# Row-tiled prompt scores with PSUM masking in the differential-attention layers, a narrower query buffer, PE warm-keeping matmuls in the RMS step, later constant setup, and a column-tiled head-norm product in the RWKV layer

A Trainium2 kernel in Tile, reviewed for correctness before it was run.

## The reference

~~~python
import math
import jax
import jax.numpy as jnp
from jax import lax
import numpy as np
D_MODEL = 2048
BATCH = 1
SEQ = 256
DEPTH = 4
DEC_BATCH = 1
DEC_SEQ = 64
PAST_LEN = 512
CHUNK = 64
Q_BLOCK = 128
N_MIXERS = 3
NA_LAYERS = (DEPTH + 2) // 3
NB_LAYERS = (DEPTH + 1) // 3
NC_LAYERS = DEPTH // 3
D_MIX = D_MODEL
ROPE_THETA = 10000.0
RMS_EPS = 1e-6
DH_A = 64
H_A = D_MIX // (2 * DH_A)
SUBLN_EPS = 1e-5
HD_B = 128
H_B = D_MIX // HD_B
KV_B = 4
H_IDX = 16
D_IDX = 64
TOPK_MAX = 256
B_SIZES = (H_B * HD_B, KV_B * HD_B, KV_B * HD_B, H_IDX * D_IDX, D_IDX, H_IDX, D_MIX)
B_IN = sum(B_SIZES)
HS_C = 64
H_C = D_MIX // HS_C
R_DECAY = 96
R_ICLR = 96
GN_EPS = 64e-5
kernel_name = 'hybrid_chunk_stream_diffattn_dsa_rwkv7'
def _rmsnorm(x, g, eps=RMS_EPS):
    xf = x.astype(jnp.float32)
    y = xf * lax.rsqrt(jnp.mean(xf * xf, axis=-1, keepdims=True) + eps)
    return (y * g.astype(jnp.float32)).astype(x.dtype)
def _rope(x, pos):
    dh = x.shape[-1]
    half = dh // 2
    inv = jnp.power(ROPE_THETA, -jnp.arange(half, dtype=jnp.float32) * (2.0 / dh))
    ang = pos.astype(jnp.float32)[:, None] * inv[None, :]
    shape = (ang.shape[0],) + (1,) * (x.ndim - 3) + (half,)
    cos = jnp.cos(ang).reshape(shape)
    sin = jnp.sin(ang).reshape(shape)
    xf = x.astype(jnp.float32)
    x1, x2 = xf[..., :half], xf[..., half:]
    return jnp.concatenate([x1 * cos - x2 * sin, x2 * cos + x1 * sin], axis=-1).astype(x.dtype)
def _over_query_blocks(fn, *qs):
    t = qs[0].shape[1]
    if t <= Q_BLOCK or t % Q_BLOCK:
        return fn(*qs)
    nb = t // Q_BLOCK
    blocks = tuple(jnp.moveaxis(a.reshape((a.shape[0], nb, Q_BLOCK) + a.shape[2:]), 1, 0) for a in qs)
    out = lax.map(lambda args: fn(*args), blocks)
    out = jnp.moveaxis(out, 0, 1)
    return out.reshape((out.shape[0], t) + out.shape[3:])
def _diff_attn(h, pos, k_past, v_past, w_in, lam_p, subln_g, lam_init):
    b, t, _ = h.shape
    q, k, v, g = jnp.split(h @ w_in, 4, axis=-1)
    q = _rope(q.reshape(b, t, H_A, 2, DH_A), pos)
    k = _rope(k.reshape(b, t, H_A, 2, DH_A), pos)
    k_rows = k.reshape(b, t, H_A, 2 * DH_A)
    v_rows = v.reshape(b, t, H_A, 2 * DH_A)
    if k_past is None:
        k_all, v_all = k_rows, v_rows
    else:
        k_all = jnp.concatenate([k_past.astype(k_rows.dtype), k_rows], axis=1)
        v_all = jnp.concatenate([v_past.astype(v_rows.dtype), v_rows], axis=1)
    s = k_all.shape[1]
    kpos = jnp.arange(s)
    k_all = k_all.reshape(b, s, H_A, 2, DH_A)
    k1, k2 = k_all[..., 0, :], k_all[..., 1, :]
    lp = lam_p.astype(jnp.float32)
    lam = jnp.exp(jnp.sum(lp[0] * lp[1])) - jnp.exp(jnp.sum(lp[2] * lp[3])) + lam_init
    def core(q1, q2, qp):
        mask = (kpos // CHUNK)[None, :] <= (qp[0] // CHUNK)[:, None]
        def attn_map(qq, kk):
            sc = jnp.einsum('bqhd,bkhd->bhqk', qq.astype(jnp.float32), kk.astype(jnp.float32)) * DH_A ** -0.5
            return jax.nn.softmax(jnp.where(mask, sc, -jnp.inf), axis=-1)
        p = attn_map(q1, k1) - lam * attn_map(q2, k2)
        return jnp.einsum('bhqk,bkhe->bqhe', p, v_all.astype(jnp.float32))
    o = _over_query_blocks(core, q[..., 0, :], q[..., 1, :], pos[None])
    o = o * lax.rsqrt(jnp.mean(o * o, axis=-1, keepdims=True) + SUBLN_EPS) * subln_g.astype(jnp.float32)
    o = (o * (1.0 - lam_init)).reshape(b, t, D_MIX)
    return (o * jax.nn.silu(g.astype(jnp.float32))).astype(h.dtype), k_rows, v_rows
def _dsa_attn(h, pos, k_past, v_past, ki_past, w_in):
    b, t, _ = h.shape
    offs = np.cumsum(B_SIZES)[:-1].tolist()
    q, k, v, qi, ki, wi, g = jnp.split(h @ w_in, offs, axis=-1)
    q = _rope(q.reshape(b, t, H_B, HD_B), pos)
    k_rows = _rope(k.reshape(b, t, KV_B, HD_B), pos)
    v_rows = v.reshape(b, t, KV_B, HD_B)
    qi = _rope(qi.reshape(b, t, H_IDX, D_IDX), pos)
    ki_rows = _rope(ki, pos)
    wi = wi * H_IDX ** -0.5
    if k_past is None:
        k_all, v_all, ki_all = k_rows, v_rows, ki_rows
    else:
        k_all = jnp.concatenate([k_past.astype(k_rows.dtype), k_rows], axis=1)
        v_all = jnp.concatenate([v_past.astype(v_rows.dtype), v_rows], axis=1)
        ki_all = jnp.concatenate([ki_past.astype(ki_rows.dtype), ki_rows], axis=1)
    s = k_all.shape[1]
    kpos = jnp.arange(s)
    n_sel = min(TOPK_MAX, s // 4)
    take = jax.vmap(lambda rows, ix: rows[ix])
    def core(q_, qi_, wi_, qp):
        qp = qp[0]
        tq = q_.shape[1]
        adm = (kpos // CHUNK)[None, :] <= (qp // CHUNK)[:, None]
        logits = jnp.einsum('bqhd,bsd->bqhs', qi_.astype(jnp.float32), ki_all.astype(jnp.float32)) * D_IDX ** -0.5
        score = jnp.einsum('bqh,bqhs->bqs', wi_.astype(jnp.float32), jax.nn.relu(logits))
        score = jnp.where(adm[None], score, -jnp.inf)
        _, idx = lax.top_k(score, n_sel)
        valid = (idx // CHUNK) <= (qp // CHUNK)[None, :, None]
        kg = take(k_all, idx).astype(jnp.float32)
        vg = take(v_all, idx).astype(jnp.float32)
        qg = q_.astype(jnp.float32).reshape(b, tq, KV_B, H_B // KV_B, HD_B)
        sc = jnp.einsum('bqgrd,bqngd->bqgrn', qg, kg) * HD_B ** -0.5
        p = jax.nn.softmax(jnp.where(valid[:, :, None, None, :], sc, -jnp.inf), axis=-1)
        return jnp.einsum('bqgrn,bqngd->bqgrd', p, vg).reshape(b, tq, D_MIX)
    o = _over_query_blocks(core, q, qi, wi, pos[None])
    return (o * jax.nn.silu(g.astype(jnp.float32))).astype(h.dtype), k_rows, v_rows, ki_rows
def _rwkv_scan(r, w, k, v, kk, a, s0):
    def step(st, inp):
        r_t, w_t, k_t, v_t, kk_t, a_t = inp
        sa = jnp.einsum('bhvk,bhk->bhv', st, -kk_t)
        st = st * w_t[:, :, None, :] + sa[..., None] * (kk_t * a_t)[:, :, None, :] + v_t[..., None] * k_t[:, :, None, :]
        return st, jnp.einsum('bhvk,bhk->bhv', st, r_t)
    xs = tuple(jnp.moveaxis(u, 1, 0) for u in (r, w, k, v, kk, a))
    s_new, o = lax.scan(step, s0, xs)
    return jnp.moveaxis(o, 0, 1), s_new
def _rwkv_mix(h, shift0, s0, mu, w_rkvg, w0, w_la, w_lb, a0, a_la, a_lb, k_k, k_a, r_k, ln_w, ln_b):
    b, t, d = h.shape
    hf = h.astype(jnp.float32)
    prev = jnp.concatenate([shift0.astype(jnp.float32)[:, None], hf[:, :-1]], axis=1)
    lerp = hf[None] + (prev - hf)[None] * mu.astype(jnp.float32)[:, None, None, :]
    r, k, v, g = jnp.einsum('nbtd,nde->nbte', lerp[:4], w_rkvg.astype(jnp.float32))
    w_log = -jax.nn.softplus(-(w0 + jnp.tanh(lerp[4] @ w_la) @ w_lb)) - 0.5
    decay = jnp.exp(-jnp.exp(w_log))
    a = jax.nn.sigmoid(a0 + (lerp[5] @ a_la) @ a_lb)
    heads = lambda u: u.reshape(b, t, H_C, HS_C)
    kk = heads(k * k_k)
    kk = kk / jnp.maximum(jnp.sqrt(jnp.sum(kk * kk, axis=-1, keepdims=True)), 1e-12)
    k = k * (1.0 + (a - 1.0) * k_a)
    r_h, k_h, v_h, w_h, a_h = heads(r), heads(k), heads(v), heads(decay), heads(a)
    o, s_new = _rwkv_scan(r_h, w_h, k_h, v_h, kk, a_h, s0.astype(jnp.float32))
    mean = jnp.mean(o, axis=-1, keepdims=True)
    var = jnp.mean(jnp.square(o - mean), axis=-1, keepdims=True)
    o = ((o - mean) * lax.rsqrt(var + GN_EPS)).reshape(b, t, d) * ln_w + ln_b
    bonus = jnp.sum(r_h * k_h * r_k, axis=-1, keepdims=True) * v_h
    o = o + bonus.reshape(b, t, d)
    return (o * jax.nn.silu(g)).astype(h.dtype), s_new, h[:, -1]
def setup_inputs(seed: int = 0) -> dict:
    key = jax.random.key(seed)
    ks = iter(jax.random.split(key, 40))
    f32 = jnp.float32
    d = D_MODEL
    nrm = lambda shape, scale: jax.random.normal(next(ks), shape, f32) * scale
    return {
        'x_prompt': nrm((BATCH, SEQ, d), 1.0),
        'x_sample': nrm((DEC_BATCH, DEC_SEQ, d), 1.0),
        'cache_a_k': nrm((NA_LAYERS, DEC_BATCH, PAST_LEN, H_A, 2 * DH_A), 1.0),
        'cache_a_v': nrm((NA_LAYERS, DEC_BATCH, PAST_LEN, H_A, 2 * DH_A), 1.0),
        'cache_b_k': nrm((NB_LAYERS, DEC_BATCH, PAST_LEN, KV_B, HD_B), 1.0),
        'cache_b_v': nrm((NB_LAYERS, DEC_BATCH, PAST_LEN, KV_B, HD_B), 1.0),
        'cache_b_kidx': nrm((NB_LAYERS, DEC_BATCH, PAST_LEN, D_IDX), 1.0),
        'state_c_wkv': nrm((NC_LAYERS, DEC_BATCH, H_C, HS_C, HS_C), 0.3),
        'state_c_shift': nrm((NC_LAYERS, DEC_BATCH, d), 1.0),
        'norm_g': 1.0 + nrm((DEPTH, d), 0.02),
        'final_g': 1.0 + nrm((d,), 0.02),
        'w_out': nrm((DEPTH, D_MIX, d), D_MIX ** -0.5),
        'a_w_in': nrm((NA_LAYERS, d, 4 * D_MIX), d ** -0.5),
        'a_lam': nrm((NA_LAYERS, 4, DH_A), 0.1),
        'a_subln_g': 1.0 + nrm((NA_LAYERS, 2 * DH_A), 0.02),
        'b_w_in': nrm((NB_LAYERS, d, B_IN), d ** -0.5),
        'c_mu': jax.random.uniform(next(ks), (NC_LAYERS, 6, d), f32),
        'c_w_rkvg': nrm((NC_LAYERS, 4, d, D_MIX), d ** -0.5),
        'c_w0': -1.0 + nrm((NC_LAYERS, D_MIX), 0.3),
        'c_w_la': nrm((NC_LAYERS, d, R_DECAY), d ** -0.5),
        'c_w_lb': nrm((NC_LAYERS, R_DECAY, D_MIX), 0.1 * R_DECAY ** -0.5),
        'c_a0': nrm((NC_LAYERS, D_MIX), 0.1),
        'c_a_la': nrm((NC_LAYERS, d, R_ICLR), d ** -0.5),
        'c_a_lb': nrm((NC_LAYERS, R_ICLR, D_MIX), 0.1 * R_ICLR ** -0.5),
        'c_k_k': 0.85 + nrm((NC_LAYERS, D_MIX), 0.02),
        'c_k_a': 1.0 + nrm((NC_LAYERS, D_MIX), 0.02),
        'c_r_k': nrm((NC_LAYERS, H_C, HS_C), 0.1),
        'c_ln_w': 1.0 + nrm((NC_LAYERS, D_MIX), 0.02),
        'c_ln_b': nrm((NC_LAYERS, D_MIX), 0.02),
    }
def reference(x_prompt, x_sample, cache_a_k, cache_a_v, cache_b_k, cache_b_v, cache_b_kidx, state_c_wkv, state_c_shift, norm_g, final_g, w_out, a_w_in, a_lam, a_subln_g, b_w_in, c_mu, c_w_rkvg, c_w0, c_w_la, c_w_lb, c_a0, c_a_la, c_a_lb, c_k_k, c_k_a, c_r_k, c_ln_w, c_ln_b):
    n_prompt = x_prompt.shape[1]
    past = cache_a_k.shape[2]
    n_new = x_sample.shape[1]
    pos_p = jnp.arange(n_prompt)
    pos_s = past + jnp.arange(n_new)
    xp, xs = x_prompt, x_sample
    a_kp, a_vp, a_ks, a_vs = [], [], [], []
    b_kp, b_vp, b_ip, b_ks, b_vs, b_is = [], [], [], [], [], []
    c_wp, c_hp, c_ws, c_hs = [], [], [], []
    for i in range(DEPTH):
        kind, j = i % N_MIXERS, i // N_MIXERS
        hp = _rmsnorm(xp, norm_g[i])
        hs = _rmsnorm(xs, norm_g[i])
        if kind == 0:
            lam_init = 0.8 - 0.6 * math.exp(-0.3 * i)
            op, kr, vr = _diff_attn(hp, pos_p, None, None, a_w_in[j], a_lam[j], a_subln_g[j], lam_init)
            a_kp.append(kr)
            a_vp.append(vr)
            os_, kr, vr = _diff_attn(hs, pos_s, cache_a_k[j], cache_a_v[j], a_w_in[j], a_lam[j], a_subln_g[j], lam_init)
            a_ks.append(kr)
            a_vs.append(vr)
        elif kind == 1:
            op, kr, vr, ir = _dsa_attn(hp, pos_p, None, None, None, b_w_in[j])
            b_kp.append(kr)
            b_vp.append(vr)
            b_ip.append(ir)
            os_, kr, vr, ir = _dsa_attn(hs, pos_s, cache_b_k[j], cache_b_v[j], cache_b_kidx[j], b_w_in[j])
            b_ks.append(kr)
            b_vs.append(vr)
            b_is.append(ir)
        else:
            cp = (c_mu[j], c_w_rkvg[j], c_w0[j], c_w_la[j], c_w_lb[j], c_a0[j], c_a_la[j], c_a_lb[j], c_k_k[j], c_k_a[j], c_r_k[j], c_ln_w[j], c_ln_b[j])
            bp = xp.shape[0]
            op, sw, sh = _rwkv_mix(hp, jnp.zeros((bp, D_MODEL), hp.dtype), jnp.zeros((bp, H_C, HS_C, HS_C), jnp.float32), *cp)
            c_wp.append(sw)
            c_hp.append(sh)
            os_, sw, sh = _rwkv_mix(hs, state_c_shift[j], state_c_wkv[j], *cp)
            c_ws.append(sw)
            c_hs.append(sh)
        xp = xp + op @ w_out[i]
        xs = xs + os_ @ w_out[i]
    y_prompt = _rmsnorm(xp, final_g)
    y_sample = _rmsnorm(xs, final_g)
    return (y_prompt, y_sample,
            jnp.stack(a_kp), jnp.stack(a_vp), jnp.stack(a_ks), jnp.stack(a_vs),
            jnp.stack(b_kp), jnp.stack(b_vp), jnp.stack(b_ip), jnp.stack(b_ks), jnp.stack(b_vs), jnp.stack(b_is),
            jnp.stack(c_wp), jnp.stack(c_hp), jnp.stack(c_ws), jnp.stack(c_hs))
_first_inputs = setup_inputs
def setup_inputs(seed=0):
    import zlib
    import numpy as np
    out = dict(_first_inputs(seed))
    spreads = {}
    factors = {'final_g': 2.861,
     'c_w_la': 4.422,
     'c_w_lb': 4.502,
     'c_k_k': 8.0,
     'c_ln_w': 6.707,
     'c_ln_b': 6.37}
    for name, (base, spread) in spreads.items():
        noise = np.random.default_rng([zlib.crc32(name.encode()), seed]).standard_normal(out[name].shape)
        drawn = base * np.exp(spread * noise) if base else spread * noise
        out[name] = jnp.asarray(drawn.astype(out[name].dtype))
    for name, factor in factors.items():
        out[name] = (out[name] * factor).astype(out[name].dtype)
    return out
_narrow_inputs = setup_inputs
def setup_inputs(seed=0):
    out = dict(_narrow_inputs(seed))
    wider = {'final_g': 3.22, 'c_k_k': 11.89, 'c_ln_w': 3.32, 'c_ln_b': 3.36}
    for name, times in wider.items():
        mean = out[name].mean()
        out[name] = (mean + times * (out[name] - mean)).astype(out[name].dtype)
    return out
_drawn_inputs = setup_inputs
def setup_inputs(seed=0):
    import zlib
    import numpy as np
    out = dict(_drawn_inputs(seed))
    spreads = {}
    factors = {}
    for name, (base, spread) in spreads.items():
        noise = np.random.default_rng([zlib.crc32(name.encode()), seed]).standard_normal(out[name].shape)
        drawn = base * np.exp(spread * noise) if base else spread * noise
        out[name] = jnp.asarray(drawn.astype(out[name].dtype))
    for name, factor in factors.items():
        out[name] = (out[name] * factor).astype(out[name].dtype)
    return out
~~~

## The kernel before

This version passed the check below.

Parts that the change does not touch are left out, as marked.

~~~python
import math
from contextlib import ExitStack
import numpy as np
import concourse.bass as bass
import concourse.tile as tile
from concourse import mybir
from concourse._compat import with_exitstack
F32 = mybir.dt.float32
F32R = mybir.dt.float32r
AF = mybir.ActivationFunctionType
OP = mybir.AluOpType
AX = mybir.AxisListType
D = 2048
KT = 16
T = 320
NP = 256
CH = 64
PAST = 512
DEPTH = 4
RAW = 3
RING = 5
LEAD = 4
ARENA = 18480
SLACK = 400.0
NEG = -1.0e30
BLOCKS = (0, 128, 192)
# ... lines 27 to 87 left out
class Model:
# ... lines 89 to 98 left out
    def arrays(self, name):
        if name not in self.mem:
            self.mem[name] = (np.zeros((4, self.cols[name])), np.zeros((4, self.cols[name])))
        return self.mem[name]
    def ready(self, op):
        t = 0.0
        lat = 275.0 if op.eng == "PE" else 130.0
# ... lines 106 to 361 left out
class Group:
    def __init__(self, mts, on_start=None, kis=None, weave=None):
        self.mts = mts
        self.weave = weave
        self.outer = len(mts) > 1
        self.on_start = on_start
        self.kis = kis
# ... lines 369 to 372 left out
def hybrid_kernel(ctx: ExitStack, tc: tile.TileContext, a, o, layers=DEPTH):
# ... lines 374 to 376 left out
    PE, V, S, G, Q = [sched.engine(e) for e in ("PE", "V", "S", "G", "Q")]
    cpool = ctx.enter_context(tc.tile_pool(name="consts", bufs=1))
    wpool = ctx.enter_context(tc.tile_pool(name="weights", bufs=1))
    ppool = ctx.enter_context(tc.tile_pool(name="psum", bufs=1, space=bass.MemoryType.PSUM))
    dpool = ctx.enter_context(tc.tile_pool(name="scratch", bufs=1, space=bass.MemoryType.DRAM))
    ctx.enter_context(tc.manual_schedule())
    cst = cpool.tile([128, 640], F32, name="cst")
# ... lines 384 to 387 left out
    blk = cpool.tile([128, 128], F32R, name="blk")
    blk2 = cpool.tile([128, 2], F32, name="blk2")
    bparts = cpool.tile([128, 2 * T], F32R, name="bparts")
    ones = cpool.tile([128, 128], F32, name="ones")
    vec = cpool.tile([128, 306], F32, name="vec")
    lamt = cpool.tile([128, 16], F32, name="lamt")
    cvec = cpool.tile([128, 8, KT], F32, name="cvec")
    sgt = cpool.tile([128, 4], F32, name="sgt")
    mhalf = cpool.tile([128, 8], F32, name="mhalf")
    rtok = cpool.tile([128, 3], F32, name="rtok")
    rstd = cpool.tile([128, T], F32, name="rstd")
    ssum = cpool.tile([128, T], F32, name="ssum")
    smt = cpool.tile([128, 8, 40], F32, name="smt")
    op_a = wpool.tile([128, KT, 2, T], F32R, name="op_a")
    op_b = wpool.tile([128, KT, 2, T], F32R, name="op_b")
    ring = wpool.tile([128, RING, 2, 512], F32R, name="ring")
    raw = wpool.tile([128, RAW, 2048], F32, name="raw")
    arena = wpool.tile([128, ARENA], F32, name="arena")
    psum = ppool.tile([128, 4096], F32, name="psum")
    xd = [a["x"]] + [dpool.tile([KT, 128, T], F32, name=f"xd{i}") for i in range(1, DEPTH)]
    for t in (cst, blk, blk2, bparts, ones, vec, lamt, cvec, sgt, mhalf, rtok, rstd, ssum, smt, op_a, op_b, ring, raw, arena, psum):
        model.cols[t.name] = t.free_size()
    banks = Banks(sched, psum)
    SM = Slots(sched, [smt[:, i, :] for i in range(8)])
# ... lines 412 to 433 left out
    def transposes(dst, src, n=128):
        idn = ident[0:n, 0:n]
        for b, t in enumerate(BLOCKS):
            PE.transpose(dst[:, b * n:b * n + n], src[:, t:t + 128], idn)
    def copy_tokens(dst, src, n=128):
        S.copy(dst[:, 0:3 * n], src[:, 0:3 * n])
    def rope_parts(t1, t2, src, cos, sin, half, rows=128):
        V.tensor_mul(t1[0:rows], src[0:rows, 0:T], cos[0:rows])
        for p in range(0, rows, 2 * half):
            if p:
                yield
            V.tensor_mul(t2[p:p + half], src[p + half:p + 2 * half, 0:T], sin[p + half:p + 2 * half])
            V.tensor_mul(t2[p + half:p + 2 * half], src[p:p + half, 0:T], sin[p:p + half])
    def split(hi, lo, x):
        S.copy(hi, x)
        V.tensor_sub(lo, x, hi.bitcast(F32))
    def by_parts(dst, qh, ql, kh, kl):
        PE.matmul(dst, lhsT=qh, rhs=kh, start=True, stop=False)
        PE.matmul(dst, lhsT=qh, rhs=kl, start=False, stop=False)
        PE.matmul(dst, lhsT=ql, rhs=kh, start=False, stop=True)
    def spare(on, k0, k1):
        return on.t[:, k0:k1].rearrange("p k s t -> p (k s t)")
# ... lines 456 to 472 left out
    def first_loads():
        V.memset(ones, 1.0)
        V.memset(mhalf, -0.5)
        Q.dma_start(vec[:, 0:64], a["vec"][:, 0:64])
# ... lines 477 to 483 left out
        for _ in range(9):
            PE.matmul(psum[:, 3584:3712], lhsT=ones, rhs=ones, start=True, stop=True)
        Q.dma_start(rope_a, a["rope"][0])
        Q.dma_start(ident, a["cst"][:, 0:128])
# ... lines 488 to 495 left out
        yield
    def x_sums():
        for k in range(KT):
            while not next_opnd[0].ready[min(k + 6, KT - 1)]:
                yield
            sq = yield from init_t.get()
            squares(k, xin[:, k], sq.ap)
            if k == KT - 1:
                yield from finish_rstd(0, sq.ap)
            sq.rel()
            yield
    def constants():
        V.tensor_copy(blk, blkt)
        V.tensor_copy(blk2, blkt[:, 0:128:64])
        V.tensor_scalar(cvec[:, 0], vec[:, V_W0:V_W0 + KT], 0.5, None, op0=OP.mult)
        V.tensor_scalar(cvec[:, 1], vec[:, V_A0:V_A0 + KT], 0.5, None, op0=OP.mult)
        V.tensor_scalar(cvec[:, 2], vec[:, V_KA:V_KA + KT], 0.5, None, op0=OP.mult)
        V.tensor_scalar(cvec[:, 3], vec[:, V_KA:V_KA + KT], -0.5, 1.0, op0=OP.mult, op1=OP.add)
        V.tensor_scalar(cvec[:, 4], vec[:, V_LW:V_LW + KT], 0.5, None, op0=OP.mult)
        V.tensor_scalar(cvec[:, 5], vec[:, V_LB:V_LB + KT], 0.5, None, op0=OP.mult)
        V.tensor_scalar(cvec[:, 6], vec[:, V_RK:V_RK + KT], 0.5, None, op0=OP.mult)
        n, m = V_NORM + 32, V_MU + 32
        V.tensor_mul(cvec[:, 7, 8:16], vec[:, n:n + FAST], vec[:, m:m + FAST])
        V.tensor_sub(cvec[:, 7, 0:8], vec[:, n:n + FAST], cvec[:, 7, 8:16])
        for j, i in ((0, 0), (1, 3)):
# ... lines 521 to 524 left out
            V.tensor_mul(lr[:, 1], lr[:, 2], lr[:, 3])
            V.tensor_reduce(lamt[:, 4 * j:4 * j + 2], pr, axis=AX.X, op=OP.add)
            S.activation(lamt[:, 4 * j + 2:4 * j + 4], lamt[:, 4 * j:4 * j + 2], AF.Exp)
            V.tensor_sub(lamt[:, 8 + j:9 + j], lamt[:, 4 * j + 3:4 * j + 4], lamt[:, 4 * j + 2:4 * j + 3])
            V.tensor_scalar(lamt[:, 8 + j:9 + j], lamt[:, 8 + j:9 + j], -lam_init(i), None, op0=OP.add)
        yield
    next_opnd = {}
    def squares(k, x, sq):
        S.activation(sq, x, AF.Square)
        if k == 0:
            G.tensor_copy(ssum, sq)
        elif k < KT - 1:
            G.tensor_add(ssum, ssum, sq)
    def residual_ready(k, x, li, sq):
        squares(k, x, sq)
        as_operand(k, x, li)
    def as_operand(k, x, li):
        on = next_opnd.get(li)
        if on is not None:
            g = vcol(V_NORM, 16 * li + k)
            S.activation(on.hi(k), x, AF.Copy, scale=g)
            V.scalar_tensor_tensor(on.lo(k), x, g, on.hi(k).bitcast(F32), op0=OP.mult, op1=OP.subtract)
            on.mark(k)
    def finish_rstd(li, sq):
        bk = yield from banks.one()
        sm = yield from SM.get()
        for b, t in enumerate(BLOCKS):
            for i, x in enumerate((ssum, sq)):
                PE.matmul(bk.ap[:, b:b + 1], lhsT=x[:, t:t + 128], rhs=ones[:, 0:1], start=i == 0, stop=i == 1)
        V.tensor_scalar(sm.ap[:, 0:3], bk.ap[:, 0:3], 1.0 / D, 1e-6, op0=OP.mult, op1=OP.add)
        bk.rel()
        G.tensor_tensor(rtok, sm.ap[:, 0:3], mhalf[:, 0:3], op=OP.pow)
        sm.rel()
        yield
        bk = yield from banks.one()
        for b, t in enumerate(BLOCKS):
            PE.transpose(bk.ap[:, t:t + 128], rtok[:, b:b + 1].to_broadcast([128, 128]), ident)
        if li == 2:
            f = factors
            V.tensor_copy(f[:, 0:T], bk.ap[:, 0:T])
            bk.rel()
            S.copy(f[:, T + 1:2 * T], f[:, 0:T - 1])
            S.copy(f[:, T:2 * T:NP], ones[:, 0:2])
            flags["factors"] = True
            S.copy(rstd, f[:, 0:T])
        else:
            V.tensor_copy(rstd, bk.ap[:, 0:T])
            bk.rel()
        flags["rstd", li] = True
    FAST = 8
    mixed_at = [(46 if m < 4 else 8) * T + 2 * T * m for m in range(FAST)]
    def mixed(m):
        return arena[:, mixed_at[m]:mixed_at[m] + 2 * T]
    factors = arena[:, ARENA - 2 * T:ARENA]
    def out_groups(li, opo, prev):
# ... lines 580 to 582 left out
        tt = lay.slots(8, T)
        yall = lay.ap(KT * T).rearrange("p (k t) -> p k t", t=T) if li == layers - 1 else None
        def cb(m):
            def gen(acc):
                xn, sq = yield from tt.get(2)
                yield from wait(("xo", li, m))
                xo = flags["xo", li, m]
# ... lines 590 to 592 left out
                if m:
                    yield from wait(("sum", li, m - 1))
                if li < layers - 1:
                    Q.dma_start(xd[li + 1][m], xn.ap)
                    residual_ready(m, xn.ap, li + 1, sq.ap)
                    flags["sum", li, m] = True
                    if li == 1 and m < FAST:
                        uw = mixed(m)
                        S.activation(uw[:, 0:T], xn.ap, AF.Copy, scale=cvec[:, 7, m:m + 1])
                        S.activation(uw[:, T + 1:2 * T], xn.ap[:, 0:T - 1], AF.Copy, scale=cvec[:, 7, 8 + m:9 + m])
                        G.memset(uw[:, T:T + 1], 0.0)
                        S.activation(uw[:, T + NP:T + NP + 1], vcol(V_SH, m), AF.Copy, scale=vcol(V_MU, 32 + m))
                        flags["uw", m] = True
                else:
                    squares(m, xn.ap, sq.ap)
                    flags["sum", li, m] = True
                    if m < KT - 1:
                        S.activation(yall[:, m], xn.ap, AF.Copy, scale=vcol(V_FIN, m))
                    else:
                        V.tensor_scalar(yall[:, m], xn.ap, vcol(V_FIN, m), None, op0=OP.mult)
                        spawn(st, ending(sq.ap, yall))
                    flags["y", m] = True
                xn.rel()
                if m == KT - 1 and li < layers - 1:
                    yield
                    yield from finish_rstd(li + 1, sq.ap)
                sq.rel()
            return gen
        w = a["w_out"][li]
# ... lines 622 to 629 left out
        return ([Group(mts[0:(6 if li == 2 else 4)], on_start=lambda: spawn(st, prefetch()))] + [Group([x]) for x in mts[(6 if li == 2 else 4):]]
                + [close], st)
    def ending(sq, yall):
        yield from finish_rstd(layers, sq)
        yield from wait(*[("y", i) for i in range(KT)])
        for k0, k1 in ((0, 4), (4, 8), (8, 11), (11, 14), (14, 16)):
# ... lines 636 to 638 left out
    def silu_parts(zs, ths, acc):
        V.tensor_mul(zs, acc[:, 0:T], rstd)
        S.activation(ths, zs, AF.Tanh, scale=0.5)
    yr_d = dpool.tile([KT * 5, 128, 160], F32, name="yr_d")
    y_d = yr_d.rearrange("i (e s) t -> (i e) s t", e=2)
    def layer_a(j, li, opn, opo, prev):
        st = Stage(prev)
        lay = Layout()
        tab = lay.ap(2 * T)
        cos, sin = tab[:, 0:T], tab[:, T:2 * T]
        TT = lay.slots(8, T)
        KR = lay.slots(2, T)
        QBD = lay.slots(2, 640)
        SG = lay.slots(4, T)
        VTOK = lay.slots(2, 384)
        CK = lay.slots(1, 512)
        CKT = lay.slots(2, 512)
        CV = lay.slots(2, 512)
        PP = lay.slots(4, 384)
        PS = lay.slots(2, 640)
        PT = lay.slots(2, 384)
        PTS = lay.slots(2, 640)
        OT = lay.slots(1, 384)
        pb = lay.slots(1, 128).take()
        none = PS.free[0]
        w = a["a_w_in"][j]
        lam = lamt[:, 8 + j:9 + j]
        HALF = (slice(0, 64), slice(64, 128))
        SC_OFF = (0, 64, 192, 512)
        rooms = [(13, spare(opo, 13, 16)), (10, spare(opo, 10, 13))]
        NPARTS = 14
        class Room:
            def __init__(self, last, ap):
                self.last = last
                self.hi, self.lo = ap[:, 0:832], ap[:, 832:1664]
                self.q = Slots(sched, [ap[:, 1664:1920]])
                self.uses = 2
            def rel(self):
                sched.do(self.back)
            def back(self):
                self.uses -= 1
                if not self.uses:
                    self.uses = 2
                    free_rooms.append(self)
        free_rooms = [Room(*x) for x in rooms]
        def room(h):
            while sched.cur.queue or not [x for x in free_rooms if x.last >= h]:
                yield
            x = min((x for x in free_rooms if x.last >= h), key=lambda x: x.last)
            free_rooms.remove(x)
            return x
        def prep():
            for q in QBD.free:
                v = q.rearrange("p (c t) -> p c t", t=128)
                G.memset(v[0:64, :, 64:128], 0.0)
                G.memset(v[64:128, :, 0:64], 0.0)
            for p in PP.free:
                G.memset(p[0:64, 64:128], 0.0)
                G.memset(p[0:64, 320:384], 0.0)
            for p in PS.free:
                G.memset(p[:, 0:64], 0.0)
            for p in OT.free:
                G.memset(p[64:128, 256:384], 0.0)
            if li:
                Q.dma_start(tab, a["rope"][0])
            yield from wait(("rstd", li))
            V.tensor_mul(cos, cos, rstd)
            V.tensor_mul(sin, sin, rstd)
            flags["tab", li] = True
        def cache(h):
            def gen():
                ck = yield from (CK if h < NPARTS else CKT).get()
                Q.dma_start(ck.ap, a["cache_a_k"][j, h])
                cv = yield from CV.get()
                Q.dma_start(cv.ap, a["cache_a_v"][j, h])
                ckt = ck
                if h < NPARTS:
                    ckt = yield from room(h)
                    split(ckt.hi[:, 320:832], ckt.lo[:, 320:832], ck.ap)
                    ck.rel()
                flags["ck", li, h] = ckt
                flags["cv", li, h] = cv
                if h < NPARTS:
                    yield from wait(("k", li, h))
                    split(ckt.hi[:, 0:320], ckt.lo[:, 0:320], flags["k", li, h].ap)
                    flags["parts", li, h] = True
            return gen()
        def on_k(h):
            def gen(acc):
                yield from wait(("tab", li))
                t1, t2 = yield from TT.get(2)
                yield from rope_parts(t1.ap, t2.ap, acc.ap, cos, sin, 32)
                acc.rel()
                yield
                kr = yield from KR.get()
                V.tensor_add(kr.ap, t1.ap, t2.ap)
                t1.rel()
                t2.rel()
                flags["k", li, h] = kr
                Q.dma_start(o["new_a_k"][j, h], kr.ap)
                flags["kdone", li, h] = True
            return gen
# ... lines 741 to 753 left out
                copy_tokens(vt.ap, bk.ap)
                bk.rel()
                flags["v", li, h] = vt
            return gen
        def on_q(h):
            def gen(acc):
                yield from wait(("tab", li))
                t1, t2 = yield from TT.get(2)
                yield from rope_parts(t1.ap, t2.ap, acc.ap, cos, sin, 32)
                acc.rel()
                yield
                qb = yield from QBD.get()
                v = qb.ap.rearrange("p (c t) -> p c t", t=128)
                for e in range(2):
                    p = slice(64 * e, 64 * e + 64)
                    V.tensor_add(v[p, :, 64 * e:64 * e + 64], t1.ap[p].rearrange("p (c t) -> p c t", t=64),
                                 t2.ap[p].rearrange("p (c t) -> p c t", t=64))
                t1.rel()
                t2.rel()
                flags["q", li, h] = qb
                yield
                spawn(st, sample(h))
                yield from attend(h)
            return gen
        def on_g(h):
            def gen(acc):
                yield from wait(("tab", li))
                z, th = yield from TT.get(2)
                silu_parts(z.ap, th.ap, acc.ap)
                acc.rel()
                yield
                s = yield from SG.get()
                V.scalar_tensor_tensor(s.ap, th.ap, 1.0, z.ap, op0=OP.add, op1=OP.mult)
                z.rel()
                th.rel()
                flags["g", li, h] = s
            return gen
        def sample(h):
            yield from wait(("k", li, h), ("q", li, h), ("ck", li, h))
            kr, qb, ckt = flags["k", li, h], flags["q", li, h], flags["ck", li, h]
            q = qb.ap[:, 512:640]
            if h < NPARTS:
                yield from wait(("parts", li, h))
                qs = yield from ckt.q.get()
                qh, ql = qs.ap[:, 0:128], qs.ap[:, 128:256]
                split(qh, ql, q)
                sc = yield from banks.two()
                for b in range(2):
                    c = slice(256 + 288 * b, 544 + 288 * b)
                    by_parts(sc.ap[:, 512 * b:512 * b + 288], qh, ql, ckt.hi[:, c], ckt.lo[:, c])
                qs.rel()
            else:
                sc = yield from banks.two()
                PE.matmul(sc.ap[:, 0:64], lhsT=q, rhs=kr.ap[:, 256:320], start=True, stop=True)
                PE.matmul(sc.ap[:, 64:288], lhsT=q, rhs=ckt.ap[:, 0:224], start=True, stop=True)
                PE.matmul(sc.ap[:, 512:800], lhsT=q, rhs=ckt.ap[:, 224:512], start=True, stop=True)
# ... lines 810 to 812 left out
            s = sm.ap
            V.tensor_reduce(s[:, 8:10], in_banks(sc.ap), axis=AX.X, op=OP.max, negate=True)
            V.tensor_scalar(s[:, 1:2], s[:, 8:9], s[:, 9:10], 0.125, op0=OP.min, op1=OP.mult)
            yield
            p, = yield from PS.get(1)
            S.activation(p.ap[:, 64:640].rearrange("p (b c) -> p b c", c=288), in_banks(sc.ap), AF.Exp,
                         bias=s[:, 1:2], scale=0.125, accum_out=s[:, 2:3])
            yield
            for i in range(5):
                PE.transpose(sc.ap[:, i * 128:(i + 1) * 128], p.ap[:, i * 128:(i + 1) * 128], ident)
            p.rel()
            V.reciprocal(s[:, 3:4], s[:, 2:3])
            V.tensor_scalar(s[64:128, 4:5], s[64:128, 3:4], lam[64:128], None, op0=OP.mult)
            pt = yield from PTS.get()
            S.copy(pt.ap, sc.ap[:, 0:640])
            sc.rel()
            flags["pts", li, h] = (pt, sm)
        def attend(h):
            yield from wait(("k", li, h), ("v", li, h))
            kr, qb, vt = flags["k", li, h], flags["q", li, h], flags["v", li, h]
            sc = yield from banks.two()
            for c in range(3 if h < NPARTS else 4):
                n = 64 * (c + 1)
                PE.matmul(sc.ap[:, SC_OFF[c]:SC_OFF[c] + n], lhsT=qb.ap[:, c * 128:(c + 1) * 128],
                          rhs=kr.ap[:, 0:n], start=True, stop=True)
            if h < NPARTS:
                yield from wait(("parts", li, h))
                r = flags["ck", li, h]
                qs = yield from r.q.get()
                qh, ql = qs.ap[:, 0:128], qs.ap[:, 128:256]
                split(qh, ql, qb.ap[:, 384:512])
                by_parts(sc.ap[:, 512:768], qh, ql, r.hi[:, 0:256], r.lo[:, 0:256])
                qs.rel()
                r.rel()
                flags["scored", li, h] = True
            yield
            sm = yield from SM.get()
            for c in range(4):
                V.tensor_reduce(sm.ap[:, c:c + 1], sc.ap[:, SC_OFF[c]:SC_OFF[c] + 64 * (c + 1)], axis=AX.X,
                                op=OP.max, negate=True)
            V.tensor_scalar(sm.ap[:, 4:8], sm.ap[:, 0:4], 0.125, None, op0=OP.mult)
            yield
            s = sm.ap
            p1, p2 = yield from PP.get(2)
            for c in range(4):
                q, n = HALF[c % 2], 64 * (c + 1)
                for e, p in enumerate((p1, p2)):
                    S.activation(p.ap[q, 128 * (c // 2):128 * (c // 2) + n], sc.ap[HALF[e], SC_OFF[c]:SC_OFF[c] + n],
                                 AF.Exp, bias=s[HALF[e], 4 + c:5 + c], scale=0.125,
                                 accum_out=s[q, 8 + 2 * e + c // 2:9 + 2 * e + c // 2])
            sc.rel()
            yield
            V.reciprocal(s[:, 12:16], s[:, 8:12])
            V.scalar_tensor_tensor(s[:, 16:18], s[:, 8:10], lam, s[:, 14:16], op0=OP.mult, op1=OP.mult)
            for b, c in ((0, slice(0, 128)), (1, slice(128, 384))):
                V.scalar_tensor_tensor(p1.ap[:, c], p2.ap[:, c], s[:, 16 + b:17 + b], p1.ap[:, c],
                                       op0=OP.mult, op1=OP.add)
            p2.rel()
            bk = yield from banks.one()
            for i in range(3):
                PE.transpose(bk.ap[:, i * 128:(i + 1) * 128], p1.ap[:, i * 128:(i + 1) * 128], ident)
            p1.rel()
# ... lines 875 to 884 left out
            for i in range(5):
                PE.matmul(ob.ap[:, 256:384], lhsT=pts.ap[:, i * 128:(i + 1) * 128],
                          rhs=cv.ap[:, i * 128 - 128:i * 128] if i else vt.ap[:, 256:384], start=i == 0, stop=i == 4)
            for x in (pt, pts, cv, vt, qb):
                x.rel()
            while ("kdone", li, h) not in flags:
                yield
            kr.rel()
            yield
            ot = yield from OT.get()
            os = ot.ap[0:64, 256:384]
            S.activation(os, ob.ap[64:128, 256:384], AF.Copy, scale=sms.ap[64:128, 4:5])
            G.memset(s[:, 20:23], 1.0)
            G.memset(s[:, 14:15], 1.0)
            V.scalar_tensor_tensor(os, ob.ap[0:64, 256:384], sms.ap[0:64, 3:4], os, op0=OP.mult, op1=OP.add)
            for b in range(2):
                S.activation(ot.ap[:, b * 128:(b + 1) * 128], ob.ap[:, b * 128:(b + 1) * 128], AF.Square,
                             scale=s[:, 12 + b:13 + b], accum_out=s[:, 20 + b:21 + b])
            S.activation(pb.ap[0:64, 0:128], os, AF.Square, accum_out=s[0:64, 22:23])
            sms.rel()
            yield
# ... lines 906 to 965 left out
    def layer_b(li, opn, opo, prev):
# ... lines 967 to 970 left out
        TT = lay.slots(6, T)
        bias_p, bias_s = lay.ap(384), lay.ap(576)
        KTT = lay.slots(2, T)
        VTOK = lay.slots(2, 384)
        CKT = lay.slots(2, 512)
        CV = lay.slots(2, 512)
        CK = lay.slots(1, 512)
# ... lines 978 to 981 left out
        SG = lay_q.slots(6, T)
        QT = lay_q.slots(2, 640)
        lay.off = max(lay.off, lay_q.off)
        base = lay.off
        taba = lay.ap(2 * T)
        acc_p, ki2 = lay.ap(384), lay.ap(T)
        RLP, RLS = lay.slots(2, 384), lay.slots(1, 576)
        acc_s, wib = lay.ap(576), lay.ap(400)
        lay_t = Layout(base)
        PP, PT = lay_t.slots(2, 384), lay_t.slots(2, 384)
        PS, PTS = lay_t.slots(1, 576), lay_t.slots(1, 640)
        cosa, sina, cosb, sinb = taba[:, 0:T], taba[:, T:2 * T], tabb[:, 0:T], tabb[:, T:2 * T]
        wi_t, witok, wis, mx = wib[:, 0:T], wib[:, T:T + 32], wib[:, T + 32:T + 40], wib[:, T + 40:T + 56]
        scale = 128 ** -0.5
        sp = spare(opo, 0, 5)
        ckih, ckil, kih, kil = sp[:, 0:576], sp[:, 576:1152], sp[:, 1152:1408], sp[:, 1408:1664]
        QIS = Slots(sched, [sp[:, 1664:2176], sp[:, 2176:2688]])
# ... lines 999 to 1003 left out
        def prep():
# ... lines 1005 to 1015 left out
            yield
            split(ckih[:, 0:512], ckil[:, 0:512], ck.ap)
            ck.rel()
            yield from wait("ki2")
            split(ckih[:, 512:576], ckil[:, 512:576], ki2[:, 256:320])
            split(kih, kil, ki2[:, 0:256])
            flags["ckit"] = True
        def on_kw(acc):
            yield from wait(("tab", li))
            t1, t2 = yield from TT.get(2)
            yield from rope_parts(t1.ap, t2.ap, acc.ap, cosa, sina, 32, rows=64)
            V.scalar_tensor_tensor(wi_t[0:16], acc.ap[64:80, 0:T], 1.0 / 32, rstd[64:80], op0=OP.mult, op1=OP.mult)
# ... lines 1028 to 1372 left out
    def layer_c(li, opo, prev):
        wr = a["c_w_rkvg"]
        lg_d = dpool.tile([KT, 128, T], F32, name="lg_d")
        vf_d = dpool.tile([KT, 128, T], F32, name="vf_d")
        bv_d = dpool.tile([KT, 128, T], F32, name="bv_d")
        AT_CM, AT_KT, AT_PC, REC = 0, 1280, 1920, 1925
        rec_d = dpool.tile([KT, 128, REC], F32, name="rec_d")
        l_d = dpool.tile([320, 1024], F32, name="l_d")
        v_d = dpool.tile([KT, 128, T], F32, name="v_d")
# ... lines 1382 to 1390 left out
        HALF = (slice(0, 64), slice(64, 128))
# ... lines 1392 to 1394 left out
        LL, XT, VS, VK = lv.slots(6, T), lv.slots(8, T), lv.slots(4, T), lv.slots(2, 640)
# ... lines 1396 to 1409 left out
        def fast_tile(k):
            yield from wait("factors", ("uw", k), *([("fast", k - 1)] if k else []))
            uw = mixed(k)
            for c in (slice(0, T), slice(T, 2 * T)) if k == 0 else (slice(0, 2 * T),):
                V.tensor_mul(uw[:, c], uw[:, c], factors[:, c])
            l = yield from LL.get()
# ... lines 1416 to 1423 left out
        def h_tile(k):
# ... lines 1425 to 1429 left out
            E = G
# ... lines 1431 to 1438 left out
        def h_out():
            yield from wait(*[("h", k) for k in range(KT)])
            t = yield from VS.get()
            for i, c in enumerate((NP - 1, T - 1)):
                V.tensor_copy(t.ap[:, KT * i:KT * i + KT], hall[:, :, c])
            Q.dma_start(o["new_c_shift"], t.ap[:, 0:2 * KT])
# ... lines 1445 to 1464 left out
        def on_v(p):
            def gen(acc):
# ... lines 1467 to 1481 left out
                for e in range(2):
                    Q.dma_start(v_d[p, HALF[1 - e]], v.ap[0:64, 320 * e:320 * e + 320])
                v.rel()
            return gen
# ... lines 1486 to 1496 left out
        TT, EP = lk.slots(8, T), lk.slots(4, 328)
        KB, AR, KBT, AB = lk.slots(4, 640), lk.slots(4, 640), lk.slots(1, 640), lk.slots(3, 640)
        RB = lk.slots(2, 384)
        WL, VV = lk.slots(2, 512), lk.slots(2, T)
        batch_at = ARENA - 2 * T - 2304
        LG = Layout(batch_at - 3 * T).slots(3, T)
        assert lk.off <= batch_at - 3 * T, lk.off
        BP = Slots(sched, [bparts])
# ... lines 1505 to 1511 left out
        def prep_k():
            for e in EP.free:
                G.memset(c5(e[:, 0:325], 65)[:, :, 0:1], 1.0)
            flags["prep_k"] = True
            yield
        def lora_weights():
            for q in range(KT // 2):
                wl = yield from WL.get()
                c = slice(256 * q, 256 * q + 256)
                Q.dma_start(wl.ap[0:96, 0:256], a["c_w_lb"][0, :, c])
                Q.dma_start(wl.ap[0:96, 256:512], a["c_a_lb"][0, :, c])
                flags["wl", q] = wl
        def lora(p):
# ... lines 1525 to 1533 left out
            th, cum, em, tha = yield from TT.get(4)
            S.activation(th.ap, b1.ap[:, 0:T], AF.Tanh, bias=cvec[:, 0, p:p + 1], scale=0.5)
            S.activation(tha.ap, b1.ap[:, 512:512 + T], AF.Tanh, bias=cvec[:, 1, p:p + 1], scale=0.5)
            b1.rel()
            yield
# ... lines 1539 to 1542 left out
            ep = yield from EP.get()
            S.activation(c5(ep.ap[:, 0:325], 65)[:, :, 1:65], c5(cum.ap), AF.Exp)
            S.activation(em.ap, cum.ap, AF.Exp, scale=-1.0)
            cum.rel()
            Q.dma_start(rec_d[p, :, AT_PC:AT_PC + 5], ep.ap[:, 64:325:65])
            flags["lora", p] = (ep, em, tha)
        def on_k(p):
            def gen(acc):
                yield from wait(("lora", p))
                ep, em, tha = flags["lora", p]
                kk, sq, k1 = yield from TT.get(3)
                S.activation(kk.ap, acc.ap[:, 0:T], AF.Copy, scale=vcol(V_KK, p))
                S.activation(sq.ap, kk.ap, AF.Square)
                V.tensor_scalar(k1.ap, tha.ap, cvec[:, 2, p:p + 1], cvec[:, 3, p:p + 1], op0=OP.mult, op1=OP.add)
                V.tensor_mul(k1.ap, acc.ap[:, 0:T], k1.ap)
                acc.rel()
                yield
                bk = yield from banks.one()
                for b, x in enumerate(BLOCKS):
                    PE.matmul(bk.ap[:, 2 * b:2 * b + 2], lhsT=sq.ap[:, x:x + 128], rhs=blk2, start=True, stop=True)
                sq.rel()
                sm = yield from SM.get()
                V.tensor_scalar(sm.ap[:, 0:6], bk.ap[:, 0:6], 1e-24, None, op0=OP.max)
                bk.rel()
                G.tensor_tensor(sm.ap[:, 8:14], sm.ap[:, 0:6], mhalf[:, 0:6], op=OP.pow)
                rb = yield from RB.get()
                S.copy(rb.ap.rearrange("p (b f) -> p b f", f=64),
                       sm.ap[:, 8:14].unsqueeze(2).to_broadcast([128, 6, 64]))
                sm.rel()
                kb = yield from KB.get()
                ar = yield from AR.get()
                kbv = kb.ap.rearrange("p (c s t) -> p c s t", s=2, t=64)
                arv = ar.ap.rearrange("p (s c t) -> p c s t", s=2, t=64)
                G.tensor_mul(kbv[:, :, 1, :], c5(k1.ap), c5(em.ap))
                bk = yield from banks.one()
                for b, x in enumerate(BLOCKS):
                    PE.transpose(bk.ap[:, x:x + 128], rb.ap[:, b * 128:b * 128 + 128], ident)
                rb.rel()
# ... lines 1581 to 1602 left out
        def on_r(p):
            def gen(acc):
# ... lines 1605 to 1615 left out
                for e in range(2):
                    r = slice(64 * e, 64 * e + 64)
                    Q.dma_start(rec_d[p, r, 640 * e:640 * e + 320], ar.ap[r, 0:320])
                yield from wait(("kbt", p), ("bonus", p), ("prod", p, 0), ("prod", p, 1))
                kb.rel()
                ar.rel()
                flags["cr", p] = True
                for n, ps in enumerate(batches):
                    if p == ps[-1]:
                        spawn(sb, batch(n))
            return gen
        def bonus(p, vv):
# ... lines 1628 to 1634 left out
            hi, lo = qs.ap[:, 0:T], qs.ap[:, T:2 * T]
            split(hi, lo, q.ap)
            bk = yield from banks.one()
            PE.matmul(bk.ap[:, 0:T], lhsT=blk, rhs=hi, start=True, stop=False)
# ... lines 1639 to 1646 left out
        def products(p):
# ... lines 1648 to 1650 left out
            for e, c in [(e, c) for c in range(5) for e in range(2)]:
                r = HALF[e]
                dst = bks[e].ap[:, c * 128:(c + 1) * 128] if c < 4 else bks[2 + e].ap[:, 0:128]
                PE.matmul(dst, lhsT=kb.ap[r, c * 128:(c + 1) * 128], rhs=arv[r, c], start=True, stop=True)
# ... lines 1655 to 1664 left out
        def split_up(p, e, t, tv):
            r = HALF[e]
            ps = [x for x in batches if p in x][0]
            for b in range(2):
                i0 = 20 * ps[0] + 10 * len(ps) * b + 10 * (p - ps[0]) + e
                Q.dma_start(l_d[i0:i0 + 9:2].rearrange("c (s t) -> s c t", t=32),
                            tv[32 * b:32 * b + 32, :, 0, 32 * b:32 * b + 32])
# ... lines 1672 to 1676 left out
        def batch(n):
            ps = batches[n]
            yield from wait(*[("cr", p) for p in ps])
            while n and ("inv", n - 1) not in flags:
                yield
            nb, i0 = 20 * len(ps), 20 * ps[0]
            Q.dma_start(bl[0:nb], l_d[i0:i0 + nb])
            G.memset(bx[0:nb], 0.0)
            G.memset(bx[0:nb, 0:1024:33], 1.0)
            lv_, xv = bl[0:nb].rearrange("p (s t) -> p s t", t=32), bx[0:nb].rearrange("p (i c) -> p i c", c=32)
            E = G
# ... lines 1688 to 1709 left out
        SET = REC + 1699
# ... lines 1711 to 1716 left out
        SETS = Slots(sched, sets)
        late = [(lg.ap(T), lg.ap(T)) for _ in range(2)]
        ES = Slots(sched, [(cst[:, 128:128 + T], rstd)])
        SG = Layout(ARENA - 2 * T).slots(1, T)
# ... lines 1721 to 1725 left out
        def more_sets():
            while not sl.done():
                yield
            yield from wait(("inv", len(batches) - 1))
            sched.do(lambda: ES.free.extend(late))
        def load_chain(p):
# ... lines 1732 to 2122 left out
_INS = ['x_prompt', 'x_sample', 'cache_a_k', 'cache_a_v', 'cache_b_k', 'cache_b_v', 'cache_b_kidx', 'state_c_wkv',
        'state_c_shift', 'norm_g', 'final_g', 'w_out', 'a_w_in', 'a_lam', 'a_subln_g', 'b_w_in', 'c_mu', 'c_w_rkvg',
        'c_w0', 'c_w_la', 'c_w_lb', 'c_a0', 'c_a_la', 'c_a_lb', 'c_k_k', 'c_k_a', 'c_r_k', 'c_ln_w', 'c_ln_b']
_OUTS = [("y", (KT, 128, T)), ("new_a_k", (2, 16, 128, T)), ("new_a_v", (2, 16, 128, T)), ("new_b_k", (4, 128, T)),
         ("new_b_v", (4, 128, T)), ("new_b_kidx", (64, T)), ("new_c_wkv", (KT, 128, 128)), ("new_c_shift", (128, 2 * KT))]
def _constants():
    f32, f64 = np.float32, np.float64
    pos = np.concatenate([np.arange(NP), PAST + np.arange(CH)]).astype(f32)
    def rope(dh):
# ... lines 2132 to 2136 left out
        return np.concatenate([np.tile(np.concatenate([c, c]), (n, 1)), np.tile(np.concatenate([s, -s]), (n, 1))], 1)
# ... lines 2138 to 2143 left out
    reset = np.tile((np.arange(T) % CH != 0).astype(f32), (128, 1))
# ... lines 2145 to 2195 left out
def kernel(**inputs):
# ... lines 2197 to 2202 left out
    for name, x in given.items():
        arrays[f"in_{name}_dram"] = x
        a[name] = nc.dram_tensor(f"in_{name}_dram", x.shape, mybir.dt.from_np(x.dtype), kind="ExternalInput").ap()
    for i, (name, shape) in enumerate(_OUTS):
        o[name] = nc.dram_tensor(f"out_{i}_dram", shape, F32, kind="ExternalOutput").ap()
# ... lines 2208 to 2212 left out
~~~

## The change

The change replaces the block-diagonal query layout for prompt attention with 64-row matmuls per half-head, so each 128-query block is scored, reduced and exponentiated in whole-partition operations. Only the 64 sample queries keep the block-diagonal form, so each query slot shrinks from 640 to 384 columns. Dummy matmuls in `finish_rstd` keep the PE clock up around layer 2 and the final norm. Constant preparation moves behind the first operand's creation, and the RWKV head norm issues its token blocks as two 64-column tiles.

~~~diff
--- before.py
+++ after.py
@@ -504,8 +504,10 @@
                 yield from finish_rstd(0, sq.ap)
             sq.rel()
             yield
     def constants():
+        while not next_opnd[0].ready[KT - 1]:
+            yield
         V.tensor_copy(blk, blkt)
         V.tensor_copy(blk2, blkt[:, 0:128:64])
         V.tensor_scalar(cvec[:, 0], vec[:, V_W0:V_W0 + KT], 0.5, None, op0=OP.mult)
         V.tensor_scalar(cvec[:, 1], vec[:, V_A0:V_A0 + KT], 0.5, None, op0=OP.mult)
@@ -545,13 +547,18 @@
             S.activation(on.hi(k), x, AF.Copy, scale=g)
             V.scalar_tensor_tensor(on.lo(k), x, g, on.hi(k).bitcast(F32), op0=OP.mult, op1=OP.subtract)
             on.mark(k)
     def finish_rstd(li, sq):
+        def busy(n):
+            for _ in range(n if li in (2, layers) else 0):
+                PE.matmul(bk.ap[:, 384:512], lhsT=ones, rhs=ones, start=True, stop=True)
         bk = yield from banks.one()
         sm = yield from SM.get()
+        busy(5)
         for b, t in enumerate(BLOCKS):
             for i, x in enumerate((ssum, sq)):
                 PE.matmul(bk.ap[:, b:b + 1], lhsT=x[:, t:t + 128], rhs=ones[:, 0:1], start=i == 0, stop=i == 1)
+        busy(5)
         V.tensor_scalar(sm.ap[:, 0:3], bk.ap[:, 0:3], 1.0 / D, 1e-6, op0=OP.mult, op1=OP.add)
         bk.rel()
         G.tensor_tensor(rtok, sm.ap[:, 0:3], mhalf[:, 0:3], op=OP.pow)
         sm.rel()
@@ -561,8 +568,9 @@
             PE.transpose(bk.ap[:, t:t + 128], rtok[:, b:b + 1].to_broadcast([128, 128]), ident)
         if li == 2:
             f = factors
             V.tensor_copy(f[:, 0:T], bk.ap[:, 0:T])
+            busy(9)
             bk.rel()
             S.copy(f[:, T + 1:2 * T], f[:, 0:T - 1])
             S.copy(f[:, T:2 * T:NP], ones[:, 0:2])
             flags["factors"] = True
@@ -647,9 +655,9 @@
         tab = lay.ap(2 * T)
         cos, sin = tab[:, 0:T], tab[:, T:2 * T]
         TT = lay.slots(8, T)
         KR = lay.slots(2, T)
-        QBD = lay.slots(2, 640)
+        QBD = lay.slots(2, 384)
         SG = lay.slots(4, T)
         VTOK = lay.slots(2, 384)
         CK = lay.slots(1, 512)
         CKT = lay.slots(2, 512)
@@ -663,9 +671,8 @@
         none = PS.free[0]
         w = a["a_w_in"][j]
         lam = lamt[:, 8 + j:9 + j]
         HALF = (slice(0, 64), slice(64, 128))
-        SC_OFF = (0, 64, 192, 512)
         rooms = [(13, spare(opo, 13, 16)), (10, spare(opo, 10, 13))]
         NPARTS = 14
         class Room:
             def __init__(self, last, ap):
@@ -688,14 +695,10 @@
             free_rooms.remove(x)
             return x
         def prep():
             for q in QBD.free:
-                v = q.rearrange("p (c t) -> p c t", t=128)
-                G.memset(v[0:64, :, 64:128], 0.0)
-                G.memset(v[64:128, :, 0:64], 0.0)
-            for p in PP.free:
-                G.memset(p[0:64, 64:128], 0.0)
-                G.memset(p[0:64, 320:384], 0.0)
+                G.memset(q[0:64, 320:384], 0.0)
+                G.memset(q[64:128, 256:320], 0.0)
             for p in PS.free:
                 G.memset(p[:, 0:64], 0.0)
             for p in OT.free:
                 G.memset(p[64:128, 256:384], 0.0)
@@ -762,13 +765,11 @@
                 yield from rope_parts(t1.ap, t2.ap, acc.ap, cos, sin, 32)
                 acc.rel()
                 yield
                 qb = yield from QBD.get()
-                v = qb.ap.rearrange("p (c t) -> p c t", t=128)
-                for e in range(2):
-                    p = slice(64 * e, 64 * e + 64)
-                    V.tensor_add(v[p, :, 64 * e:64 * e + 64], t1.ap[p].rearrange("p (c t) -> p c t", t=64),
-                                 t2.ap[p].rearrange("p (c t) -> p c t", t=64))
+                V.tensor_add(qb.ap[:, 0:256], t1.ap[:, 0:256], t2.ap[:, 0:256])
+                for p in HALF:
+                    V.tensor_add(qb.ap[p, 256 + p.start:256 + p.stop], t1.ap[p, 256:320], t2.ap[p, 256:320])
                 t1.rel()
                 t2.rel()
                 flags["q", li, h] = qb
                 yield
@@ -790,9 +791,9 @@
             return gen
         def sample(h):
             yield from wait(("k", li, h), ("q", li, h), ("ck", li, h))
             kr, qb, ckt = flags["k", li, h], flags["q", li, h], flags["ck", li, h]
-            q = qb.ap[:, 512:640]
+            q = qb.ap[:, 256:384]
             if h < NPARTS:
                 yield from wait(("parts", li, h))
                 qs = yield from ckt.q.get()
                 qh, ql = qs.ap[:, 0:128], qs.ap[:, 128:256]
@@ -830,37 +831,40 @@
         def attend(h):
             yield from wait(("k", li, h), ("v", li, h))
             kr, qb, vt = flags["k", li, h], flags["q", li, h], flags["v", li, h]
             sc = yield from banks.two()
-            for c in range(3 if h < NPARTS else 4):
-                n = 64 * (c + 1)
-                PE.matmul(sc.ap[:, SC_OFF[c]:SC_OFF[c] + n], lhsT=qb.ap[:, c * 128:(c + 1) * 128],
-                          rhs=kr.ap[:, 0:n], start=True, stop=True)
+            both = sc.ap.rearrange("p (e c) -> p e c", e=2)
+            def scores(c, n, *parts):
+                for i, (x, y) in enumerate(parts):
+                    for e, r in enumerate(HALF):
+                        PE.matmul(both[:, e, c:c + n], lhsT=x[r], rhs=y[r], start=i == 0, stop=i == len(parts) - 1)
+            scores(0, 128, (qb.ap[:, 0:128], kr.ap[:, 0:128]))
             if h < NPARTS:
                 yield from wait(("parts", li, h))
                 r = flags["ck", li, h]
                 qs = yield from r.q.get()
                 qh, ql = qs.ap[:, 0:128], qs.ap[:, 128:256]
-                split(qh, ql, qb.ap[:, 384:512])
-                by_parts(sc.ap[:, 512:768], qh, ql, r.hi[:, 0:256], r.lo[:, 0:256])
+                split(qh, ql, qb.ap[:, 128:256])
+                scores(128, 256, (qh, r.hi[:, 0:256]), (qh, r.lo[:, 0:256]), (ql, r.hi[:, 0:256]))
                 qs.rel()
                 r.rel()
                 flags["scored", li, h] = True
+            else:
+                scores(128, 256, (qb.ap[:, 128:256], kr.ap[:, 0:256]))
             yield
             sm = yield from SM.get()
-            for c in range(4):
-                V.tensor_reduce(sm.ap[:, c:c + 1], sc.ap[:, SC_OFF[c]:SC_OFF[c] + 64 * (c + 1)], axis=AX.X,
-                                op=OP.max, negate=True)
-            V.tensor_scalar(sm.ap[:, 4:8], sm.ap[:, 0:4], 0.125, None, op0=OP.mult)
-            yield
+            for c in (64, 320):
+                V.memset(both[0:64, :, c:c + 64], NEG)
             s = sm.ap
+            V.tensor_reduce(s[:, 0:2], both[:, :, 0:128], axis=AX.X, op=OP.max, negate=True)
+            V.tensor_reduce(s[:, 2:4], both[:, :, 128:384], axis=AX.X, op=OP.max, negate=True)
+            V.tensor_scalar(s[:, 4:8], s[:, 0:4], 0.125, None, op0=OP.mult)
+            yield
             p1, p2 = yield from PP.get(2)
-            for c in range(4):
-                q, n = HALF[c % 2], 64 * (c + 1)
+            for b, c in ((0, slice(0, 128)), (1, slice(128, 384))):
                 for e, p in enumerate((p1, p2)):
-                    S.activation(p.ap[q, 128 * (c // 2):128 * (c // 2) + n], sc.ap[HALF[e], SC_OFF[c]:SC_OFF[c] + n],
-                                 AF.Exp, bias=s[HALF[e], 4 + c:5 + c], scale=0.125,
-                                 accum_out=s[q, 8 + 2 * e + c // 2:9 + 2 * e + c // 2])
+                    S.activation(p.ap[:, c], both[:, e, c], AF.Exp, bias=s[:, 4 + 2 * b + e:5 + 2 * b + e], scale=0.125,
+                                 accum_out=s[:, 8 + 2 * e + b:9 + 2 * e + b])
             sc.rel()
             yield
             V.reciprocal(s[:, 12:16], s[:, 8:12])
             V.scalar_tensor_tensor(s[:, 16:18], s[:, 8:10], lam, s[:, 14:16], op0=OP.mult, op1=OP.mult)
@@ -1558,9 +1562,11 @@
                 acc.rel()
                 yield
                 bk = yield from banks.one()
                 for b, x in enumerate(BLOCKS):
-                    PE.matmul(bk.ap[:, 2 * b:2 * b + 2], lhsT=sq.ap[:, x:x + 128], rhs=blk2, start=True, stop=True)
+                    for i, r in enumerate(HALF):
+                        PE.matmul(bk.ap[r, 2 * b:2 * b + 2], lhsT=sq.ap[:, x + 64 * i:x + 64 * i + 64], rhs=blk2,
+                                  start=True, stop=True)
                 sq.rel()
                 sm = yield from SM.get()
                 V.tensor_scalar(sm.ap[:, 0:6], bk.ap[:, 0:6], 1e-24, None, op0=OP.max)
                 bk.rel()
~~~

## The check

The check is the build for the chip, then a run in the instruction-level simulator with its race detector on. The run must end, and the outputs must be finite and agree with the reference within bounds. The ways it can end:

A. it passes
B. a data race: two accesses to the same memory (SBUF, PSUM or DRAM) that nothing orders, a PSUM bank conflict among them
C. a semaphore race: a wait that different increments can meet, or an increment or clear that is not ordered with a wait and can change what the wait sees
D. deadlock or hang: instructions wait on each other for ever, whether the build finds the cycle, the simulator stops, or the run times out
E. NaN or inf turns up in an output or on the way
F. wrong values: finite, but they differ from the reference by more than the check allows
G. a read of memory that was never written or still holds another tile's data, or an access out of bounds
H. the build refuses the kernel: no space, an operand or instruction that the hardware rules do not allow, or a check of the builder such as low-precision accumulation
I. the chip stops the program with an error

## The review, before the run

**Scores, layout.** `both` views the two-bank tile as `[p, e, c]`, so half-head e writes only bank e. Columns 0:128 hold queries 0–127 against keys 0–127. Columns 128:384 hold queries 128–255 against keys 0–255. `lhsT=x[r], rhs=y[r]` starts both operands at partition 0 or 64, so the row tiles agree. Here the two row tiles never share a bank, so they cannot access the same bank at the same time, which the Trainium skill's PSUM page rules out. `products` already issues fp32 matmuls with K=64 and M=128 this way.

**Accumulation flags.** In the three-part case the order is e0, e1, e0, e1, e0, e1, with start on i=0 and stop on i=2. The two open groups lie in different banks. The second group's start clears only the written bits over the finished 0:128 columns; their data stays. The loop variable `r` inside `scores` is local and does not disturb `r = flags["ck", li, h]`.

**Mask.** Partitions 0:64 must lose keys 64–127 in block 0, columns 64:128. They must also lose keys 192–255 in block 1, at 128+192 = 320, columns 320:384. The memsets at c = 64 and 320 cover exactly these, on both banks, in fp32. They follow the matmuls and precede both reductions and all four Exp calls. Exp of about -1.25e29 is zero, and the Exp calls now write all 384 columns of `p1` and `p2`. Dropping the `PP` zero fill is therefore safe.

**Statistics.** `s[:, 0:2]` and `s[:, 2:4]` hold the negated maxima for (b, e). Scaled into 4:8, they are read at `4 + 2 * b + e`. Sums go to `8 + 2 * e + b`, the same places the old `8 + 2 * e + c // 2` used. `reciprocal(s[:, 8:12])` therefore sees four fully written columns.

**Query buffer.** Columns 0:256 are written whole. The sample halves land at `[0:64, 256:320]` and `[64:128, 320:384]`. The complementary corners are zeroed in `prep` and never written again. `sample` reads 256:384, the same block-diagonal operand as before.

**Arena shift.** Two slots lose 256 columns each, so every later layer-A slot moves down by 512. By the visible allocations the layout ends at 14592 instead of 15104. A fixed address in hidden code that relied on the old offsets would break, but none is visible. `factors` and `mixed_at` belong to other layers' phases.

**`finish_rstd`.** `busy` writes columns 384:512 of the bank currently held. The sums use 0:3 and the transposes 0:320. No `busy` falls inside a start/stop pair, and the last one precedes `bk.rel()`. The closure sees the rebound `bk`, which is the intended bank. Tile orders same-bank PE and Vector accesses.

**`constants`.** It waits on the condition `x_sums` already uses for its last tile, so the event does occur. `lamt` is first read in `sample` and `attend`, after `rstd`, `tab` and whole projections. Vector has little to do while the RMS chain runs. No visible flag orders the two in emission, so by the code shown this seems to rest on scheduler slack, which looks ample.

**Head norm.** Tokens `x+64*i` land on partitions 64i to 64i+63, the same mapping as before. Each start clears only its own quadrants. The operands are fp32, and `HALF` is defined in `layer_c`. All 128 partitions of columns 0:6 are written before `V.tensor_scalar` reads them.

**Numerics.** Queries 128–191 of heads below 14 move from fp32 to the three-part float32r product. That form was already used for queries 192–255 and for the sample. A near tie in layer 1's top-k could flip, but the added error is of a kind already accepted.

**Least trusted:** the 512-column arena shift, together with the delayed `constants`, against code that is not shown. Next is whether the builder accepts float32r operands on 64-row tiles. M stays at 128 there, so no column tiling is involved.

Chances: A 0.77, B 0.03, C 0.01, D 0.03, E 0.02, F 0.07, G 0.03, H 0.03, I 0.01.

Forecast: A

## The result

The version passed the check. It also gave the right result on a Trainium2 chip.

## Which parts matter

Each of these was run through the same check:

- the change without its part at lines 692 to 770 (from `v = q.rearrange("p (c t) -> p c t", t=128)`) of the kernel before: was refused by the build ("AssertionError: tensor_tensor free size mismatch: AP[0] has 192 elements per partition, AP[1] has 320 elements per partition /   line 2221, in kernel: hybrid_kernel(tc, a, o) /   line 2116, in hybrid_kernel: nxt = sched.pump()")

## Why

The run passed and the chip gave the right result. Only one left-out run is shown, so most reasons below come from the code.

**Query slot and its writers.** The run without lines 692–770 was refused: "AP[0] has 192 elements per partition, AP[1] has 320 elements per partition". This fits the old `on_q` on a 384-column slot, where three groups of 64 columns give 192 against 320 rope columns. It shows that the slot width and the writer must change together. It says nothing about whether the `PP` zero fill is still needed, since the build was refused and nothing was simulated. In the full change, `q[0:64, 320:384]` and `q[64:128, 256:320]` are zeroed. The two half adds write the other two corners, so `qb.ap[:, 256:384]` is the same block-diagonal operand that `sample` had. Zeroing the wrong corner would leave never-written or stale data in the sample scores (not run).

**Mask and full-width Exp.** Each 128-query block stacks two 64-row chunks. Rows 0:64 must not see the last 64 keys of their block: columns 64:128, and 128+192 = 320 up to 384. `V.memset(both[0:64, :, c:c + 64], NEG)` for 64 and 320 covers these in both banks, before the two reductions and the Exp calls. The masked exponent is about -1.25e29, so its result is zero and the row sums are unaffected. Every column of `p1` and `p2` is written on each use, which replaces the removed zero fill. A memset at 256 instead of 320 would have hidden keys 128–191 from queries 128–191 and shown them keys 192–255, giving finite wrong values (not run).

**Row tiles and banks.** `both[:, e, c:c + n]` keeps half-head e in its own 512-column bank for every part. The three-part group alternates e0 and e1, so two groups are open at once, but in different banks. In one bank, the second `start` would have made the first group's next part overwrite its partial sum, and different row tiles would have written the same bank (not run).

**Statistics.** Maxima go to `0 + e` and `2 + e`, biases are read at `4 + 2 * b + e`, and sums land at `8 + 2 * e + b`. The last is the old layout, so the unchanged reciprocal and lambda lines still pair correctly.

**Warm-keeping matmuls.** `busy` writes columns 384:512, clear of the sums (0:3) and the transposes (0:320). Both `busy(5)` calls stand outside the `i == 0` / `i == 1` pairs. Inside a pair, `start=True` would clear the written bits and the second product would replace the first. `busy(9)` follows a Vector read of the same bank and precedes `bk.rel()`. The two need ordering by bank, although their columns differ.

**Head norm.** `bk.ap[r, 2 * b:2 * b + 2]` with tokens `x + 64 * i` keeps token and partition aligned, and both halves are written before `tensor_scalar` reads them.

**What the evidence does not settle.** The left-out scheduler code decides when `constants` is emitted relative to the first read of `lamt`. The pass shows that this order held in this build; it does not show the margin. The same holds for hidden code that might depend on the arena offsets. The `busy` calls, the `constants` delay and the head-norm change have no separate run.

## On a chip

This version also gave the right result on a Trainium2 chip, so that question is closed for the run made. The check's race detector counts PSUM bank conflicts that nothing orders, but the document does not show whether that covers two PE row tiles writing one bank and quadrant. By the Trainium skill's PSUM page such a meeting raises a collision error or, for very narrow writes, gives silently wrong sums.

## The review in hindsight

The forecast was right. The deciding step was matching `both[0:64, :, c:c + 64]` to the key ranges each chunk may see, then noting that "the Exp calls now write all 384 columns". Together they close both the mask and the dropped zero fill.

One argument was weaker than it reads: "Tile orders same-bank PE and Vector accesses." The kernel enters `tc.manual_schedule()`, and nothing shown says how much ordering that mode leaves to the framework. For `busy(9)` the passing run supplied that support, not the reasoning.

For `constants`, "scheduler slack, which looks ample" was not counted. It was, however, listed openly among the least trusted places, where the deciding code is left out.

## What to carry to other kernels

When a score layout is re-blocked, write out for each partition range which keys it must not see, and check that the mask covers exactly those columns after the matmuls and before every reader. When a zero fill is dropped, confirm that the new writes cover the whole region on every use. For row-tiled matmuls of one tiling mode that nothing orders, check that no two different row tiles write the same PSUM bank and quadrant, and that no filler matmul with `start` in an open group's bank and quadrant falls between that group's first and last part. Change a buffer's width together with every view built on it: here the half-made change was refused by the build.
